# A change to a kernel

A Trainium2 kernel in raw Bass. Each change is traced through the code before it is run; then its result is given, and at the end why.

## The inputs

From the reference program:

~~~python
D_MODEL = 1024
BATCH = 1
SEQ = 512
DEPTH = 2
MIX_W = 768
XATT_HEADS = 4
XATT_DH = 64
XATT_W = XATT_HEADS * XATT_DH
MEM_LEN = 256
CONV_K = 3
ML_HEADS = 6
ML_DH = MIX_W // ML_HEADS
CHUNK = 128
D_IN_CONV = 3 * MIX_W + XATT_W
D_IN_MLSTM = 4 * MIX_W + 2 * ML_HEADS + XATT_W
N_CONV = (DEPTH + 1) // 2
N_MLSTM = DEPTH // 2
N_EXPERTS = 32
N_GROUPS = 8
EXPERTS_PER_GROUP = N_EXPERTS // N_GROUPS
TOP_K = 2
D_FF = 512
MOE_BLOCK = 128
ALPHA = (2.0 * DEPTH) ** 0.25
BETA = (8.0 * DEPTH) ** -0.25
LN_EPS = 1e-5
kernel_name = "hybrid_conv_mlstm_xattn_moe_deepnorm"
_drawn_inputs = setup_inputs
def setup_inputs(seed: int = 0) -> dict:
    key = jax.random.key(seed)
    ks = jax.random.split(key, 20)
    f32 = jnp.float32
    nrm = lambda k, s, sc: jax.random.normal(k, s, f32) * sc
    gate_i = nrm(ks[5], (N_MLSTM, ML_HEADS), 0.1)
    gate_f = jax.random.uniform(ks[6], (N_MLSTM, ML_HEADS), f32, 3.0, 6.0)
    return {
        "x": nrm(ks[0], (BATCH, SEQ, D_MODEL), 1.0),
        "mem": nrm(ks[1], (BATCH, MEM_LEN, D_MODEL), 1.0),
        "conv_w_in": nrm(ks[2], (N_CONV, D_MODEL, D_IN_CONV), D_MODEL ** -0.5),
        "conv_w": nrm(ks[3], (N_CONV, CONV_K, MIX_W), CONV_K ** -0.5),
        "mlstm_w_in": nrm(ks[4], (N_MLSTM, D_MODEL, D_IN_MLSTM), D_MODEL ** -0.5),
        "mlstm_gate_b": jnp.concatenate([gate_i, gate_f], axis=-1),
        "mlstm_norm_g": 1.0 + nrm(ks[7], (N_MLSTM, MIX_W), 0.02),
        "w_kv_mem": nrm(ks[8], (DEPTH, D_MODEL, 2 * XATT_W), D_MODEL ** -0.5),
        "w_out": nrm(ks[9], (DEPTH, MIX_W + XATT_W, D_MODEL), (MIX_W + XATT_W) ** -0.5 * BETA),
        "ln1_g": 1.0 + nrm(ks[10], (DEPTH, D_MODEL), 0.02),
        "ln1_b": nrm(ks[11], (DEPTH, D_MODEL), 0.02),
        "ln2_g": 1.0 + nrm(ks[12], (DEPTH, D_MODEL), 0.02),
        "ln2_b": nrm(ks[13], (DEPTH, D_MODEL), 0.02),
        "router_w": nrm(ks[14], (D_MODEL, N_EXPERTS), D_MODEL ** -0.5),
        "router_b": nrm(ks[15], (N_EXPERTS,), 0.01),
        "w_gate": nrm(ks[16], (DEPTH, N_EXPERTS, D_MODEL, D_FF), D_MODEL ** -0.5),
        "w_up": nrm(ks[17], (DEPTH, N_EXPERTS, D_MODEL, D_FF), D_MODEL ** -0.5),
        "w_down": nrm(ks[18], (DEPTH, N_EXPERTS, D_FF, D_MODEL), D_FF ** -0.5 * BETA),
    }
def setup_inputs(seed=0):
    import zlib
    import numpy as np
    out = dict(_drawn_inputs(seed))
    spreads = {}
    factors = {'mlstm_norm_g': 3.743}
    for name, (base, spread) in spreads.items():
        noise = np.random.default_rng([zlib.crc32(name.encode()), seed]).standard_normal(out[name].shape)
        drawn = base * np.exp(spread * noise) if base else spread * noise
        out[name] = __import__('jax').numpy.asarray(drawn.astype(out[name].dtype))
    for name, factor in factors.items():
        out[name] = (out[name] * factor).astype(out[name].dtype)
    return out
~~~

## The kernel

This version passes the check below. Parts that the changes do not touch are left out, as marked.

~~~python
import concourse.bass as bass
from concourse import mybir
from contextlib import ExitStack
F32 = mybir.dt.float32
F32R = mybir.dt.float32r
BF16 = mybir.dt.bfloat16
I32 = mybir.dt.int32
U32 = mybir.dt.uint32
ALU = mybir.AluOpType
ACT = mybir.ActivationFunctionType
AX = mybir.AxisListType
P = 128
D_MODEL = 1024
SEQ = 512
DEPTH = 2
# ... lines 16 to 23 left out
N_CHUNKS = SEQ // CHUNK
# ... lines 25 to 30 left out
TT = SEQ // P
KT = D_MODEL // P
MT = MEM_LEN // P
BLK = 64
RING = 3
W_UNIT = 4096
W_EXP = 3 * W_UNIT
# ... lines 38 to 57 left out
def build_trunk(nc, x, xT_in, memT_in, conv_slabs, conv_qm, mlstm_w_in, smalls, w_kv_mem, w_out,
                ln1_g, ln1_b, ln2_g, ln2_b, w_pack, out):
    ctx = ExitStack()
    with ctx:
        phase_sems = []
        def sb(name, shape, dt=F32, at=ctx):
            return at.enter_context(nc.sbuf_tensor(name, shape, dt))
        def sem(name, at=ctx):
# ... lines 66 to 74 left out
        ring_at = -(-nc.sbuf_base // 32) * 32
        ring = sb("ring", [P, RING * W_EXP])
        x_sb = sb("x_sb", [P, TT, D_MODEL])
        xT_at = -(-nc.sbuf_base // 32) * 32
# ... lines 79 to 81 left out
        before = sb("before", [P, P], BF16)
        ones_bf = sb("ones_bf", [P, P], BF16)
# ... lines 84 to 110 left out
        bank = [ctx.enter_context(nc.psum_tensor(f"bank{i}", [P, 512], F32)) for i in range(8)]
        R0, R1, R2 = (ring[:, i * W_EXP:(i + 1) * W_EXP] for i in range(RING))
        w_out_sb = R2[:, 0:8192]
        headsT = R2[:, 8192:12288].rearrange("p (k s) -> p k s", k=KT)
# ... lines 115 to 122 left out
        in_w_out = [sem(f"in_w_out{l}") for l in range(DEPTH)]
        in_w_out1 = sem("in_w_out1_first")
        in_slab, in_w = ([sem(f"{n}{i}") for i in range(2)] for n in ("in_slab", "in_w"))
        in_first = [sem(f"in_first{i}") for i in range(4)]
        in_kv, in_qm = [sem(f"in_kv{l}") for l in range(DEPTH)], sem("in_qm")
        in_mem2 = sem("in_mem2")
        in_unit = [None] * DEPTH
        def place_of(kind, e, h=0):
            n = STREAM.index((kind, e, h))
            return PLACE[n % UNITS], n // UNITS
        def unit(i):
            return ring[:, i * W_UNIT:(i + 1) * W_UNIT]
# ... lines 135 to 138 left out
        def load_unit(eng, l, n):
            kind, e, h = STREAM[n]
            at = PLACE[n % UNITS]
            eng.dma_start(unit(at), w_pack[l, e, 2 if kind == "dn" else h]).then_inc(in_unit[l][at], 16)
        def unit_landed(eng, l, kind, e, h=0):
            i, use = place_of(kind, e, h)
            eng.wait_ge(in_unit[l][i], 16 * (use + 1))
        def halves_at(name, shape, hi_at, lo_at):
            return [nc.alloc_sbuf_tensor_at(f"{name}_{part}", shape, F32R, offset=at)
                    for part, at in (("hi", hi_at), ("lo", lo_at))]
        class Attention:
            def __init__(self, tag, at, qmT, kT, v, probs, probsT, vec):
                self.qmT, self.kT, self.v, self.probs, self.probsT = qmT, kT, v, probs, probsT
                self.top, self.total, self.inv = vec
                self.scored, self.maxed, self.exped, self.normed, self.turned, self.copied, self.valued, self.out = (
                    sem(f"att_{n}_{tag}", at) for n in ("scored", "maxed", "exped", "normed", "turned", "copied",
# ... lines 155 to 186 left out
            def dve(self, dve, step, p):
# ... lines 188 to 212 left out
                else:
                    dve.wait_ge(self.valued, p + 1)
                    nc.vector.tensor_copy(headsT[:, 6 + p, :], bank[5][:, :]).then_inc(self.out, 1)
# ... lines 216 to 230 left out
        x2_half = halves_at("x2_half", [P, KT, SEQ], xT_at, ring_at + 4 * 2 * W_EXP)
        w1_half = [halves_at(f"w1_half{i}", [P, KT * P], ring_at + 4 * o, ring_at + 4 * o + 4096)
                   for i, o in enumerate((8192, 10240, 2 * W_EXP + 4096, 2 * W_EXP + 6144))]
        W1_EARLY = 2
        place_at = lambda i: ring_at + 4 * W_UNIT * i
        w_out_raw = [unit(6 + n).rearrange("p (k x) -> p k x", k=KT) for n in range(2)]
        w_out_half = [halves_at(f"w_out_half{n}", [P, KT, 512], place_at(4 - n), place_at(6 + n)) for n in range(2)]
        def conv_blocks(ph, pad, onehot, ln_rows):
            s = lambda n: sem(n, ph)
            slab = [R0[:, i * 3072:(i + 1) * 3072].rearrange("p (j k n) -> p j k n", j=3, k=KT) for i in range(2)]
            w_half = [halves_at(f"w_half{i}", [P, KT, P], ring_at + 4 * (6144 + 2048 * i), ring_at + 4 * (7168 + 2048 * i))
                      for i in range(3)]
            x_half = halves_at("x_half", [P, KT, SEQ], xT_at, ring_at + 4 * W_EXP)
            wkv = R2[:, 0:4096].rearrange("p (k n) -> p k n", k=KT)
            wkv_half = halves_at("wkv_half", [P, KT, 2 * XATT_W], ring_at + 4 * (W_EXP + 4096), ring_at + 4 * 2 * W_EXP)
            mem_half = halves_at("mem_half", [P, KT, MEM_LEN], ring_at + 4 * (2 * W_EXP + 4096), ring_at + 4 * (W_EXP + 10240))
# ... lines 247 to 251 left out
            wide = onehot.rearrange("p t g r -> p (t g r)").bitcast(F32)
# ... lines 253 to 258 left out
            w_hi_ready, w_lo_ready = s("p0_w_hi"), s("p0_w_lo")
# ... lines 260 to 263 left out
            att = Attention("a", ph, qmT, kmT0, vm0, probs, probsT, vec)
            conv = lambda f: [("cg", f), ("xin", f), ("bg", f)]
# ... lines 266 to 271 left out
            pieces = [st for st in units if st[0] in ("cg", "xin", "bg", "qm")]
            split_script = [("W0", 0), ("X", 0), ("W0", 1)] + [("X", k) for k in range(1, KT)] + [("W", 1)]
# ... lines 274 to 296 left out
            def place_free(eng, i):
                if i >= 3:
                    eng.wait_ge(projected, units.index(pieces[i - 3]) + 1)
# ... lines 300 to 306 left out
            def conv_pool(pool):
# ... lines 308 to 313 left out
                nc.gpsimd.memset(ones_bf[:, :], 1.0).then_inc(const_ready, 1)
# ... lines 315 to 341 left out
            def conv_sp(sp):
                def load_slab(f):
                    if f >= 2:
                        sp.wait_ge(w_lo_ready, pieces.index(("bg", f - 2)))
                    sp.dma_start(R0[:, (f % 2) * 3072:(f % 2 + 1) * 3072], conv_slabs[f]).then_inc(in_slab[f % 2], 16)
                def load_first(i, a, b):
                    sp.dma_start(R0[:, a:b], conv_slabs[0, :, a:b]).then_inc(in_first[i], 16)
# ... lines 349 to 364 left out
                sp.wait_ge(projected, units.index(("vm", 0, 1)) + 1)
                sp.dma_start(w_out_sb, w_out[0]).then_inc(in_w_out[0], 16)
                for f in range(3, MIX_W // P):
                    load_slab(f)
            def conv_pe(pe):
# ... lines 370 to 373 left out
                for st in script:
# ... lines 375 to 379 left out
                    else:
# ... lines 381 to 387 left out
                        if st in pieces:
                            i = pieces.index(st)
                            if i:
                                pe.wait_ge(w_lo_ready, i)
# ... lines 392 to 410 left out
            def conv_act(act):
                n = 0
                for st in split_script:
                    kind = st[0]
                    if kind == "W":
                        raw = raw_weights(act, st[1])
                        place_free(act, st[1])
                        nc.scalar.copy(w_half[st[1] % 3][0][:, :, :], raw).then_inc(w_hi_ready, 1)
                    elif kind == "W0":
                        b = st[1]
                        raw = first_weights(act, b)
                        nc.scalar.copy(w_half[0][0][:, 4 * b:4 * b + 4, :], raw).then_inc(first_hi, 1)
                    elif kind == "M":
                        act.wait_ge(in_mem, 16)
                        nc.scalar.copy(mem_half[0][:, :, :], memT).then_inc(kv_hi, 1)
                    elif kind == "K":
                        z = slice(256 * st[1], 256 * st[1] + 256)
                        act.wait_ge(in_kv[0], 16)
                        nc.scalar.copy(wkv_half[0][:, :, z], wkv[:, :, z]).then_inc(kv_hi, 1)
                    elif kind == "X":
# ... lines 431 to 433 left out
                        nc.scalar.copy(x_half[0][:, k, :], x_raw[:, k, :]).then_inc(x_hi_ready, 1)
                    elif kind == "O":
                        k = st[1]
                        if k == 0:
                            act.wait_ge(in_w_out[0], 16)
                        nc.scalar.copy(w_out_half[0][0][:, k, :], w_out_raw[0][:, k, :]).then_inc(out_hi, 1)
                    elif kind in ("S", "T", "V"):
                        att.act(act, kind, st[1])
                    else:
                        if kind in on_act:
# ... lines 444 to 455 left out
                            nc.scalar.copy(dst, o).then_inc(by_act, 1)
                        n += 1
            def conv_dve(dve):
# ... lines 459 to 462 left out
                for st in split_script:
                    kind = st[0]
                    if kind == "W":
                        raw, (hi, lo) = raw_weights(dve, st[1]), w_half[st[1] % 3]
                        dve.wait_ge(w_hi_ready, st[1])
                        nc.vector.tensor_tensor(lo[:, :, :], raw, hi[:, :, :], ALU.subtract).then_inc(w_lo_ready, 1)
                    elif kind == "W0":
# ... lines 470 to 472 left out
                        nc.vector.tensor_tensor(lo[:, z, :], raw, hi[:, z, :], ALU.subtract).then_inc(first_lo, 1)
                    elif kind == "M":
                        dve.wait_ge(kv_hi, 1)
                        nc.vector.tensor_tensor(mem_half[1][:, :, :], memT, mem_half[0][:, :, :], ALU.subtract).then_inc(kv_lo, 1)
                    elif kind == "K":
                        z = slice(256 * st[1], 256 * st[1] + 256)
                        dve.wait_ge(kv_hi, st[1] + 2)
                        nc.vector.tensor_tensor(wkv_half[1][:, :, z], wkv[:, :, z], wkv_half[0][:, :, z],
                                                ALU.subtract).then_inc(kv_lo, 1)
                    elif kind == "X":
                        k = st[1]
                        dve.wait_ge(x_hi_ready, k + 1)
                        nc.vector.tensor_tensor(x_half[1][:, k, :], x_raw[:, k, :], x_half[0][:, k, :],
                                                ALU.subtract).then_inc(x_ready, 1)
# ... lines 487 to 493 left out
                    elif kind in ("xin", "bg"):
# ... lines 495 to 508 left out
                        else:
                            nc.vector.tensor_tensor(headsT[:, f, :], cb, o[:, :], ALU.mult).then_inc(by_dve, 1)
# ... lines 511 to 519 left out
            def heads_valued(eng):
                eng.wait_ge(att.valued, 2)
            def head_ready(eng, k):
                if k < 6:
                    eng.wait_ge(by_dve, 2 * k + 2)
                else:
                    eng.wait_ge(att.out, k - 5)
# ... lines 527 to 538 left out
        def gates_of_picks(mem_l, ready):
# ... lines 540 to 551 left out
            V.tensor_tensor(parts[:, :, 2, :], rest[:, :, :], parts[:, :, 1, :], ALU.subtract).then_inc(ready, 1)
        def out_blocks(l, ph, mem_l, pad, ln_rows, conv, xgT0, ln2_rows, xturned, xcopied, stored, indexed):
            s = lambda n: sem(f"p1_{n}_{l}", ph)
# ... lines 555 to 569 left out
            var_ready, std_ready, inv_ready, normed = s("var"), s("std"), s("inv"), s("normed")
            chosen, counted, first_marked, marked, coded = s("chosen"), s("counted"), s("first"), s("marked"), s("coded")
            CODE_BANK, FIRST_BANK, T_BANK, GW_BANK = bank[1], bank[2:4], bank[6:8], bank[6]
            CODES, PICKED, POS_AT = 2 + PER_GROUP, N_EXPERTS + N_GROUPS, 256
            w_raw, w_half = w_out_raw, w_out_half
            h_half = halves_at(f"heads_half_{l}", [P, KT, SEQ], xT_at, place_at(8))
            logits_of = lambda t: bank[t % 2][:, 0:N_EXPERTS]
            pos_of = lambda t: bank[t % 2][:, POS_AT:POS_AT + PICKED]
            totals = CODE_BANK[:, POS_AT:POS_AT + PICKED]
            def out_sp(sp):
                if conv:
                    conv["taps_done"](sp)
                for row, dst in ((ln1_g, ln_g), (ln1_b, ln_b)):
                    sp.dma_start(dst[:, :], row[l].unsqueeze(0).broadcast_to([P, D_MODEL])).then_inc(in_ln, 16)
                if conv:
# ... lines 585 to 595 left out
                sp.wait_ge(b_done, TT)
# ... lines 597 to 608 stand in the diff
                        pe.wait_ge(summed, t - 1)
# ... lines 610 to 658 left out
                if conv:
# ... lines 660 to 671 stand in the diff
                                 start=True, stop=True).then_inc(gw_summed, 1)
# ... lines 673 to 711 left out
            def out_act(act):
# ... lines 713 to 722 left out
                    nc.scalar.activation(score[:, t, :], logit[:, :], ACT.Sigmoid).then_inc(scored, 1)
# ... lines 724 to 730 stand in the diff
                        nc.scalar.copy(w_half[0][0][:, k, :], w_raw[0][:, k, :])
                    nc.scalar.copy(h_half[0][:, k, :], headsT[:, k, :]).then_inc(hi_ready, 1)
                act.wait_ge(in_w_out[l], 16)
                for k in range(KT):
                    nc.scalar.copy(w_half[1][0][:, k, :], w_raw[1][:, k, :]).then_inc(hi1_ready, 1)
# ... lines 736 to 754 left out
            def out_dve(dve):
# ... lines 756 to 806 left out
                def place(t):
# ... lines 808 to 811 left out
                    V.scalar_tensor_tensor(slot1[:, t, :], pos[:, N_EXPERTS:PICKED], 1.0, taken[:, t, N_EXPERTS:PICKED], ALU.add, ALU.mult)
# ... lines 813 to 819 stand in the diff
                    V.tensor_tensor(h_half[1][:, k, :], headsT[:, k, :], h_half[0][:, k, :], ALU.subtract).then_inc(lo_ready, 1)
                for k in range(KT):
                    dve.wait_ge(hi1_ready, k + 1)
                    V.tensor_tensor(w_half[1][1][:, k, :], w_raw[1][:, k, :], w_half[1][0][:, k, :],
                                    ALU.subtract).then_inc(lo1_ready, 1)
# ... lines 825 to 862 left out
                V.tensor_scalar(tok_of_slot[:, :], idx_f[:, :], -1.0, float(SEQ), ALU.mult, ALU.add).then_inc(indexed, 1)
# ... lines 864 to 882 left out
        def expert_phase(l, mem_l):
# ... lines 884 to 886 left out
            with ph:
                s = lambda n: sem(f"{n}_{l}", ph)
# ... lines 889 to 896 left out
                if l == 0:
                    conv_sp, conv_pool, conv_pe, conv_act, conv_dve, conv = conv_blocks(ph, pad, mem_l["onehot"][:, :, :, :], ln_rows)
                else:
                    conv = None
# ... lines 901 to 925 left out
                LAST = N_EXPERTS - 1
# ... lines 927 to 935 left out
                with nc.Block() as block:
                    @block.sync
                    def _(sp):
                        def unit_free(n):
                            kind, e, h = STREAM[n]
                            if kind == "gu":
                                sp.wait_ge(gu_done, 2 * e + h + 1)
                            else:
                                sp.wait_ge(y_done, e + 1)
                        def vacated(place):
                            unit_free(max(n for n in range(len(STREAM)) if PLACE[n % UNITS] == place))
                        if l == 0:
                            conv_sp(sp)
                        out_sp(sp)
                        for row, dst in ((ln2_g, ln_g), (ln2_b, ln_b)):
                            sp.dma_start(dst[0:1, :], row[l].unsqueeze(0)).then_inc(in_ln, 16)
                        for n in range(UNITS, len(STREAM) - 1):
                            unit_free(n - UNITS)
                            load_unit(sp, l, n)
                        at, _ = place_of("dn", LAST)
                        unit_free(len(STREAM) - 1 - UNITS)
                        for f, done in ((0, in_unit[l][at]), (1, last_dn)):
                            sp.dma_start(down_view(at)[:, f], w_pack[l, LAST, 2].rearrange("p (f c d) -> p f c d", f=2, c=2)[:, f]
                                         ).then_inc(done, 16)
                        if not last_layer:
                            vacated(7)
                            sp.dma_start(wkv, w_kv_mem[1].rearrange("p (k n) -> p k n", k=KT)).then_inc(in_kv[1], 16)
                            vacated(8)
                            sp.dma_start(memT, memT_in.rearrange("p (k m) -> p k m", k=KT)).then_inc(in_mem2, 16)
                            vacated(0)
                            load_mlstm_slab(sp, 0)
                            vacated(1)
                            load_mlstm_slab(sp, 1)
                        later_sp(sp)
                        for i in range(3):
                            sp.wait_ge(scattered[i], 16 * len(range(i, N_GROUPS, 3)))
                        if not last_layer:
                            for t in range(TT):
                                sp.dma_start(x_sb[:, t, :], x2_dram[t * P:(t + 1) * P, :]).then_inc(back[t], 16)
                    @block.gpsimd
                    def _(pool):
                        def gather(g):
                            if g >= 3:
                                pool.wait_ge(scattered[g % 3], 16 * (g // 3))
                            nc.gpsimd.indirect_dma_start(xg[g % 3], None, x1_rows,
                                                         bass.IndirectOffsetOnAxis(ap=tok_of_slot[:, g:g + 1], axis=0),
                                                         bounds_check=SEQ - 1, oob_is_err=False
                                                         ).then_inc(gathered[g % 3], 16)
                        if l == 0:
                            conv_pool(pool)
                        pool.wait_ge(indexed, 1)
                        pool.wait_ge(stored, 16 * TT)
                        pool.wait_ge(xturned, 2)
                        for g in range(3):
                            gather(g)
                        for g in range(N_GROUPS):
                            pool.wait_ge(normed, g + 1)
                            nc.gpsimd.indirect_dma_start(to_rows,
                                                         bass.IndirectOffsetOnAxis(ap=tok_of_slot[:, g:g + 1], axis=0),
                                                         xg[g % 3], None, bounds_check=SEQ - 1, oob_is_err=False
                                                         ).then_inc(scattered[g % 3], 16)
                            if g + 3 < N_GROUPS:
                                gather(g + 3)
                        later_pool(pool)
                    @block.tensor
                    def _(pe):
# ... lines 1002 to 1161 left out
                    def _(act):
# ... lines 1163 to 1213 left out
                    def _(dve):
# ... lines 1215 to 1319 left out
        def later_blocks(l, ph, x1_rows, to_rows, ln_g, ln_b, scattered):
# ... lines 1321 to 1360 left out
            def later_sp(sp):
# ... lines 1362 to 1366 left out
                def step(e, n, b):
                    sp.wait_ge(y_done, n + 1)
                    for h, done in ((0, in_gu1), (1, in_gu1), (2, in_dn1)):
                        sp.dma_start(unit(3 + h), w_pack[l, bass.ds(e, 1), h].rearrange("o p x -> p (o x)")).then_inc(done, 16)
# ... lines 1371 to 1446 left out
            def later_dve(dve):
# ... lines 1448 to 1490 left out
                def after():
                    for t in range(TT):
# ... lines 1493 to 1500 left out
                        V.scalar_tensor_tensor(x, x, m[:, 0:1], ln_g, ALU.subtract, ALU.mult).then_inc(scaled, 1)
# ... lines 1502 to 1508 left out
        def mlstm_phase():
# ... lines 1510 to 1512 left out
            with ph:
                s = lambda n: sem("p4_" + n, ph)
                w_half = w1_half
# ... lines 1516 to 1525 left out
                cols = sb("cols", [P, N_CHUNKS, P], at=ph)
                vec = (sb("att_top1", [P, 16], at=ph), sb("att_sum1", [P, 8], at=ph), sb("att_inv1", [P, 8], at=ph))
                row = lambda i: headsT[0:ML_HEADS, i, :]
                in_gate, log_f, b_row, t_row, decay_out = row(0), row(1), row(2), row(3), headsT[:, 5, :]
                cell = lambda i, n: R0[:, 4096 + i * 784:4096 + i * 784 + ML_HEADS * n].rearrange("p (h d) -> p h d", h=ML_HEADS)
                S, kw, qC, state = cell(1, P), cell(2, P), cell(3, HD), cell(4, HD)
                ex_late = sb("ex_late", [P, 2, ML_HEADS * P], at=ph)
                ex_rows = [take(9240 + ML_HEADS * P * c, ML_HEADS * P) if c < 2 else ex_late[:, c - 2, :] for c in range(N_CHUNKS)]
# ... lines 1534 to 1539 stand in the diff
                std6 = [sb(f"std6_{i}", [P, ML_HEADS], at=ph) for i in range(2)]
                shift6 = [sb(f"shift6_{i}", [P, ML_HEADS], at=ph) for i in range(2)]
# ... lines 1542 to 1547 stand in the diff
                g_abs, g_exp, b_ready, m_ready = s("g_abs"), s("g_exp"), s("b_ready"), s("m_ready")
                rows_ready, cols_turned = s("rows_ready"), s("cols_turned")
                att = Attention("b", ph, qmT, kmT, vm, probs, probsT, vec)
# ... lines 1551 to 1555 left out
                pieces = [st for st in script if st[0] not in ("S", "T", "V", "cols")]
                pieces += [("wide", i) for i in range(8, 12)]
                IN_CELL = len(pieces) - 1
                split_script = [("W", 2)]
                for st in script:
                    if st in pieces and pieces.index(st) + 3 < IN_CELL:
                        split_script.append(("W", pieces.index(st) + 3))
# ... lines 1563 to 1568 stand in the diff
                        return 0
                    return 4 + n // 4 if kind == "wide" else 1 + (n + (6 if kind == "k" else 0)) // 4
                results, ends = [], []
                for i, (kind, n) in enumerate(pieces[:-4]):
                    if kind != "wide":
                        results.append((kind, n, 2 + i % 3, kind != "gates"))
# ... lines 1575 to 1604 left out
                with nc.Block() as block:
                    @block.gpsimd
                    def _(pool):
                        pool_chain.bind(pool)
                        then = pool_chain.then
                        then(nc.gpsimd.memset(row_sel[:, :, :], 0.0))
                        then(nc.gpsimd.affine_select(out=row_sel[:, :, :], in_=row_sel[:, :, :], compare_op=ALU.not_equal,
                                                     fill=1.0, base=0, pattern=[[-1, ML_HEADS], [0, P]], channel_multiplier=1))
                        then(nc.gpsimd.memset(v_aug[:, :, :, ML_DH:HD], 1.0))
                        nc.gpsimd.memset(decay_out[:, :], 0.0).then_inc(consts, 1)
                    @block.sync
                    def _(sp):
                        for i in range(2, len(slabs)):
                            if i == 3:
                                sp.wait_ge(m_ready, 1)
                                sp.dma_start(top_dram.rearrange("c (h p) -> h c p", h=ML_HEADS),
                                             top_row.rearrange("h (c p) -> h c p", c=N_CHUNKS)).then_inc(top_out, 16)
                            if i == len(slabs) - 1:
                                sp.wait_ge(top_out, 16)
                                sp.wait_ge(att.valued, 2)
                                for c in range(N_CHUNKS):
# ... lines 1626 to 1631 stand in the diff
                        i = m = 0
                        for kind, n in script:
                            if kind in ("S", "T", "V"):
                                if (kind, n) == ("S", 0):
                                    read_out(pe, 2)
                                att.pe(pe, kind, n)
                                continue
                            if kind == "cols":
                                pe.wait_ge(rows_ready, 1)
                                pe.wait_ge(consts, 1)
                                pe.wait_ge(att.out, 2)
# ... lines 1643 to 1649 left out
                            if i >= W1_EARLY:
                                pe.wait_ge(w_lo_ready, i + 1 - W1_EARLY)
# ... lines 1652 to 1668 left out
                            else:
                                hi, lo = (a[:, :].rearrange("p (k n) -> p k n", k=2) for a in w_half[i % 4])
                                if n == 0:
                                    pe.wait_ge(att.copied, 8)
# ... lines 1673 to 1692 left out
                    def _(act):
                        act_chain.bind(act)
                        then = act_chain.then
                        def take_out(m):
                            what, n, b, _ = results[m]
# ... lines 1698 to 1724 left out
                        for st in split_script:
                            kind = st[0]
                            if kind in ("S", "T", "V"):
                                att.act(act, kind, st[1])
                                if st == ("S", 0):
                                    gate_rows()
                            elif kind == "E":
# ... lines 1732 to 1738 stand in the diff
                                raw = raw_weights(act, i)
                                if i >= 4:
                                    act.wait_ge(projected, ends[i - 4])
                                for part, of in raw:
                                    last = nc.scalar.copy(of(w_half[i % 4][0]), part)
# ... lines 1744 to 1749 left out
                    def _(dve):
# ... lines 1751 to 1754 left out
                        for st in split_script:
                            kind = st[0]
                            if kind in ("S", "T", "V"):
                                att.dve(dve, kind, st[1])
                            elif kind == "E":
# ... lines 1760 to 1762 left out
                                for h in range(ML_HEADS):
# ... lines 1764 to 1769 stand in the diff
                                V.tensor_copy(decay[:, :, :].rearrange("p h c -> p (h c)"),
                                              bank[5][:, 0:ML_HEADS * N_CHUNKS]).then_inc(cols_read, 1)
                            elif kind == "W":
                                i = st[1]
                                raw, (hi, lo) = raw_weights(dve, i), w_half[i % 4]
                                dve.wait_ge(w_hi_ready, i + 1 - W1_EARLY)
                                for part, of in raw:
                                    last = V.tensor_tensor(of(lo), part, of(hi), ALU.subtract)
                                last.then_inc(w_lo_ready, 1)
# ... lines 1779 to 1812 left out
                            elif st[1] == 3:
                                for t in range(TT):
                                    dve.wait_ge(projected, ended(m))
                                    V.tensor_copy(v_aug[:, t, 0:4, 0:ML_DH],
                                                  bank[results[m][2]][:, :].rearrange("p (h d) -> p h d", h=4)).then_inc(by_dve, 1)
# ... lines 1818 to 1829 stand in the diff
            by_2 = lambda a: a[:, :].rearrange("p (k n) -> p k n", k=2)
            s = lambda n: sem("p5_" + n, ph)
            w_hi, w_lo, o_done, o_out = s("w_hi"), s("w_lo"), s("o_done"), s("o_out")
            weighed = s("weighed")
            k_turned, k_weighed, inter, intra, added = s("k_turned"), s("k_weighed"), s("inter"), s("intra"), s("added")
# ... lines 1835 to 1841 stand in the diff
            with nc.Block() as block:
# ... lines 1843 to 1850 stand in the diff
                    o_steps = [(c, k) for c in range(N_CHUNKS) for k in range(KT)]
                    def open_gates(n):
                        for _ in range(n):
                            c, k = o_steps.pop(0)
                            if c and k == 0:
                                pe.wait_ge(o_out, c)
# ... lines 1857 to 1863 left out
                            if k == KT - 1:
                                last.then_inc(o_done, 1)
                    def front(c, fill):
# ... lines 1867 to 1873 left out
                        if c < N_CHUNKS - 1:
                            if c:
                                pe.wait_ge(k_weighed, c)
# ... lines 1877 to 1879 left out
                    def turn_out(c):
                        pe.wait_ge(h_ready, c + 1)
                        if c < N_CHUNKS - 1:
                            pe.wait_ge(added, 2 * min(c + 2, N_CHUNKS))
                        for h in range(ML_HEADS):
# ... lines 1885 to 1895 stand in the diff
                            pe.wait_ge(inter_read, 2 * c - 2 + i)
# ... lines 1897 to 1900 left out
                    def within(c):
                        pe.wait_ge(weighed, c + 1)
# ... lines 1903 to 1910 left out
                    def update(c):
                        pe.wait_ge(k_weighed, c + 1)
                        pe.wait_ge(weighed, c + 1)
# ... lines 1914 to 1923 left out
                    for c in range(1, N_CHUNKS - 1):
# ... lines 1925 to 1931 left out
                        turn_out(c - 1)
                    with_state(N_CHUNKS - 1, 0)
                    open_gates(4)
# ... lines 1935 to 1945 stand in the diff
                        act.wait_ge(h_turned, c + 1)
                        for i in range(1 if c == N_CHUNKS - 1 else 2):
                            for j in range(3):
                                h = 3 * i + j
                                last = nc.scalar.mul(headsT[:, h, c * P:(c + 1) * P], turned_into(c)[i][:, j, :], norm_g_sb[:, h:h + 1])
                            last.then_inc(h_out, 1)
                    def normalise(c, step):
                        act.wait_ge(shifted, step)
                        for h in range(3, ML_HEADS):
                            last = nc.scalar.activation(hh[c % 2][:, h, :], hh[c % 2][:, h, :], ACT.Identity,
                                                        bias=shift6[c % 2][:, h:h + 1], scale=std6[c % 2][:, h:h + 1])
                        last.then_inc(normed6, 1)
                    def gate(c):
# ... lines 1959 to 1964 stand in the diff
                        gate(c)
                        if 0 < c < N_CHUNKS - 1:
                            write_out(c - 1)
                        act.wait_ge(var6, c + 1)
                        nc.scalar.activation(std6[c % 2][:, :], mv6[c % 2][:, :, 1], ACT.Sqrt, bias=eps_col[:, :]).then_inc(std_done, 1)
                    normalise(N_CHUNKS - 1, 2)
                    write_out(N_CHUNKS - 2)
                    write_out(N_CHUNKS - 1)
                @block.vector
                def _(dve):
# ... lines 1975 to 1979 left out
                    def weigh_keys(c):
# ... lines 1981 to 1985 left out
                        last.then_inc(k_weighed, 1)
                    def weigh_scores(c):
# ... lines 1988 to 1992 left out
                        last.then_inc(weighed, 1)
# ... lines 1994 to 2039 left out
                    def open_heads(c, a, b):
                        dve.wait_ge(o_out, c + 1)
# ... lines 2042 to 2052 left out
                    def norm_last_two():
# ... lines 2054 to 2063 left out
                        for j in range(3):
                            V.tensor_scalar(headsT[:, 3 + j, c * P:(c + 1) * P], turned_into(c)[1][:, j, :], norm_g_sb[:, 3 + j:4 + j],
                                            None, ALU.mult)
                    weigh_keys(0)
# ... lines 2068 to 2073 stand in the diff
                            set_shift(c - 1)
                        elif c:
# ... lines 2076 to 2090 left out
def kernel(**inputs):
# ... lines 2092 to 2118 left out
        at = 320 + DEPTH * KT * i
# ... lines 2120 to 2131 left out
    for name in _INS:
        a = _np.ascontiguousarray(laid[name])
        arrays[f"in_{name}"] = a
        args.append(nc.dram_tensor(f"in_{name}", a.shape, mybir.dt.from_np(a.dtype), kind="ExternalInput").ap())
# ... lines 2136 to 2139 left out
~~~

## The check

Each version is built for the chip and then run in the instruction-level simulator with its race detector on. The run must end, and the outputs must be finite and agree with the reference within bounds. A version can fail by a data race, a semaphore race, a deadlock, NaN or inf, wrong values, a read of memory that it has not written, or a refusal by the build. The simulator fills memory that was never written with NaN and refuses most reads of bytes that still belong to an earlier tile.

## Change 1, to the kernel above

~~~diff
--- before.py
+++ after.py
@@ -597,12 +597,13 @@
                 for n in (6, 7, 8):
                     load_unit(sp, l, n)
             def out_pe(pe):
+                first_ks = range(KT if conv else 6)
                 def project(o, n, t, k, first=False):
                     (w_hi, w_lo), (h_hi, h_lo) = ((a[:, k, :] for a in w_half[n]), (a[:, k, t * P:(t + 1) * P] for a in h_half))
                     for i, (a, b) in enumerate(((h_hi, w_hi), (h_lo, w_hi), (h_hi, w_lo))):
                         if first and i == 0:
                             continue
-                        last = nc.tensor.matmul(o[:, :], a, b, start=(k == 0 and i == 0), stop=(k == KT - 1 and i == 2))
+                        last = nc.tensor.matmul(o[:, :], a, b, start=(k == 0 and i == 0), stop=(k == (KT if n else len(first_ks)) - 1 and i == 2))
                     return last
                 def second(t, ks):
                     if ks[0] == 0 and t >= 2:
@@ -660,12 +661,13 @@
                     conv["all_read"](pe)
                 pe.wait_ge(hi_ready, 1)
                 for t in range(TT):
-                    nc.tensor.matmul(bank[t][:, :], h_half[0][:, 0, t * P:(t + 1) * P], w_half[0][0][:, 0, :], start=True, stop=False)
-                for k in range(KT):
+                    nc.tensor.matmul(bank[t][:, :], h_half[0][:, 0, t * P:(t + 1) * P], w_half[0][0][:, 0, :],
+                                     start=bool(conv), stop=False)
+                for k in first_ks:
                     pe.wait_ge(lo_ready, k + 1)
                     for t in range(TT):
                         last = project(bank[t], 0, t, k, first=k == 0)
-                        if k == KT - 1:
+                        if k == first_ks[-1]:
                             last.then_inc(a_done, 1)
                 pe.wait_ge(gw_ready, 1)
                 nc.tensor.matmul(GW_BANK[:, :], ones_f[:, :], gw[:, :, :, :].rearrange("p m k e -> p (m k e)"),
@@ -724,7 +726,7 @@
                 act.wait_ge(in_w_out[0] if l == 0 else in_w_out1, 16)
                 if conv:
                     conv["products_done"](act)
-                for k in range(KT):
+                for k in range(KT if conv else 6):
                     if conv:
                         conv["head_ready"](act, k)
                     else:
@@ -813,7 +815,7 @@
                     V.tensor_tensor(first_rows[:, t, :, :], pos1[:, t, 0:2].unsqueeze(2).broadcast_to([P, 2, BLK]),
                                     row1_of_block[:, :].unsqueeze(1).broadcast_to([P, 2, BLK]), ALU.is_equal).then_inc(first_marked, 1)
                 dve.wait_ge(in_w_out[0] if l == 0 else in_w_out1, 16)
-                for k in range(KT):
+                for k in range(KT if conv else 6):
                     dve.wait_ge(hi_ready, k + 1)
                     if not conv:
                         V.tensor_tensor(w_half[0][1][:, k, :], w_raw[0][:, k, :], w_half[0][0][:, k, :], ALU.subtract)
@@ -1534,6 +1536,11 @@
                 ex = [a.rearrange("p (h d) -> p h d", h=ML_HEADS) for a in ex_rows]
                 hh = [a.rearrange("p (h d) -> p h d", h=ML_HEADS) for a in (
                     qmT[:, :, :].rearrange("p j s -> p (j s)")[:, 0:ML_HEADS * P], R0[:, 0:ML_HEADS * P])]
+                att_w = halves_at("att_w", [P, 2, 512], ring_at + 4 * 2048, ring_at + 4 * 1024)
+                att_w_raw = R0[:, 1024:2048].rearrange("p (k x) -> p k x", k=2)
+                att_hi = [nc.alloc_sbuf_tensor_at(f"att_hi{j}", [P, SEQ], F32R, offset=ring_at + 4 * at)
+                          for j, at in enumerate((W_EXP + 10776, 4096))]
+                att_half = halves_at("att_half", [P, 2, SEQ], xT_at + 4 * 6 * SEQ, place_at(8) + 4 * 6 * SEQ)
                 den = sb("den", [P, ML_HEADS], at=ph)
                 stat6 = sb("stat6", [P, ML_HEADS, 6], at=ph)
                 mv6 = [sb(f"mv6_{i}", [P, ML_HEADS, 2], at=ph) for i in range(2)]
@@ -1542,6 +1549,7 @@
                 decay = pos_or_none[:, :, :].rearrange("p t e -> p (t e)")[:, 0:ML_HEADS * N_CHUNKS].rearrange(
                     "p (h c) -> p h c", h=ML_HEADS)
                 consts, cols_read = s("consts"), s("cols_read")
+                in_att_w, att_hi_ready = s("in_att_w"), s("att_hi")
                 top_out, in_top, compared, exped = s("top_out"), s("in_top"), s("compared"), s("exped")
                 w_hi_ready, w_lo_ready = s("w_hi"), s("w_lo")
                 projected, by_act, by_dve = s("projected"), s("by_act"), s("by_dve")
@@ -1563,6 +1571,8 @@
                     split_script.append(st)
                     if st[0] == "wide" and 2 <= st[1] < 2 + N_CHUNKS:
                         split_script.append(("E", st[1] - 2))
+                    if st == ("wide", 6):
+                        split_script.append(("R", 0))
                 def slab_of(i):
                     kind, n = pieces[i]
                     if kind in ("gates", "qm"):
@@ -1626,6 +1636,8 @@
                                     sp.dma_start(ex_rows[c], top_dram[c].unsqueeze(0).broadcast_to([P, ML_HEADS * P])).then_inc(in_top, 16)
                             sp.wait_ge(w_lo_ready, max(j for j in range(len(pieces)) if slab_of(j) == i - 2) + 1 - W1_EARLY)
                             load_mlstm_slab(sp, i)
+                        sp.wait_ge(w_lo_ready, pieces.index(("wide", 9)) + 1 - W1_EARLY)
+                        sp.dma_start(att_w_raw, w_out[1, :, 6 * 512:8 * 512].rearrange("p (k x) -> p k x", k=2)).then_inc(in_att_w, 16)
                     @block.tensor
                     def _(pe):
                         x_hi, x_lo = x2_half
@@ -1732,7 +1744,12 @@
                                 c = st[1]
                                 act.wait_ge(compared, c + 1)
                                 nc.scalar.activation(ex[c], ex[c], ACT.Exp, scale=-1.0).then_inc(exped, 1)
-                            elif kind == "cols":
+                                if c == N_CHUNKS - 1:
+                                    act.wait_ge(att.out, 2)
+                                    act.wait_ge(w_lo_ready, pieces.index(("wide", 4)) + 1 - W1_EARLY)
+                                    for j in range(2):
+                                        nc.scalar.copy(att_hi[j][:, :], headsT[:, 6 + j, :]).then_inc(att_hi_ready, 1)
+                            elif kind in ("cols", "R"):
                                 continue
                             elif kind == "W":
                                 i = st[1]
@@ -1764,6 +1781,10 @@
                                     last = V.scalar_tensor_tensor(ex[c][:, h, :], ex[c][:, h, :], cols[:, c, 32 + h:33 + h],
                                                                   future_big[:, :], ALU.subtract, ALU.max)
                                 last.then_inc(compared, 1)
+                            elif kind == "R":
+                                for j in range(2):
+                                    dve.wait_ge(att_hi_ready, j + 1)
+                                    V.tensor_tensor(att_half[1][:, j, :], headsT[:, 6 + j, :], att_hi[j][:, :], ALU.subtract)
                             elif kind == "cols":
                                 dve.wait_ge(cols_turned, 1)
                                 V.tensor_copy(cols[:, :, :].rearrange("p c x -> p (c x)"), bank[7][:, :])
@@ -1818,12 +1839,14 @@
                                     m += 1
                 cell_phase(ph, locals_of=dict(qT=qT, kT=kT, v_aug=v_aug, ogate=ogate, row_sel=row_sel, cols=cols, top_row=top_row,
                                               ex=ex, S=S, kw=kw, qC=qC, state=state, den=den, stat6=stat6, mv6=mv6, std6=std6, shift6=shift6,
+                                              att_w=att_w, att_w_raw=att_w_raw, att_hi=att_hi, att_half=att_half, in_att_w=in_att_w,
                                               decay=decay, hh=hh, split_in_cell=(IN_CELL, raw_weights(None, IN_CELL)[0][0])))
         def cell_phase(ph, locals_of):
             d = locals_of
             qT, kT, v_aug, ogate, row_sel, cols, top_row = (d[n] for n in ("qT", "kT", "v_aug", "ogate", "row_sel", "cols", "top_row"))
             ex, S, kw, qC, state, den = (d[n] for n in ("ex", "S", "kw", "qC", "state", "den"))
             stat6, mv6, std6, shift6, decay, hh = (d[n] for n in ("stat6", "mv6", "std6", "shift6", "decay", "hh"))
+            att_w, att_w_raw, att_hi, att_half, in_att_w = (d[n] for n in ("att_w", "att_w_raw", "att_hi", "att_half", "in_att_w"))
             HD = ML_DH + 1
             last_piece, last_raw = d["split_in_cell"]
             o_half = [w1_half[(last_piece - 3 + q) % 4] for q in range(4)]
@@ -1835,7 +1858,8 @@
             updated, state_ready, var6, std_done = s("updated"), s("state_ready"), s("var6"), s("std_done")
             h_ready, h_turned, h_out, inter_read = s("h_ready"), s("h_turned"), s("h_out"), s("inter_read")
             scored, shifted, normed6 = s("scored"), s("shifted"), s("normed6")
-            turned_into = lambda c: pair(2 if c == N_CHUNKS - 1 else 4, P)
+            att_w_hi, att_w_lo = s("att_w_hi"), s("att_w_lo")
+            turned_into = lambda c: pair(6 if c == N_CHUNKS - 1 else 4, P)
             third = lambda w: bank[6][:, 0:3 * w].rearrange("p (h d) -> p h d", h=3)
             pair = lambda b, w: [bank[b + i][:, 0:3 * w].rearrange("p (h d) -> p h d", h=3) for i in range(2)]
             W_COL, EM_COL, WS_COL = 0, 64, 96
@@ -1843,8 +1867,13 @@
                 @block.sync
                 def _(sp):
                     sp.wait_ge(o_done, N_CHUNKS)
-                    for n in range(2):
-                        sp.dma_start(unit(6 + n), w_out[1, :, n * W_UNIT:(n + 1) * W_UNIT]).then_inc(in_w_out[1] if n else in_w_out1, 16)
+                    sp.dma_start(unit(6)[:, 0:6 * 512], w_out[1, :, 0:6 * 512]).then_inc(in_w_out1, 16)
+                    sp.dma_start(unit(7), w_out[1, :, W_UNIT:2 * W_UNIT]).then_inc(in_w_out[1], 16)
+                @block.gpsimd
+                def _(pool):
+                    pool.wait_ge(o_done, N_CHUNKS)
+                    for j in range(2):
+                        nc.gpsimd.tensor_copy(att_half[0][:, j, :], att_hi[j][:, :])
                 @block.tensor
                 def _(pe):
                     x_hi, x_lo = x2_half
@@ -1885,11 +1914,14 @@
                             if c == N_CHUNKS - 1 and h == 3:
                                 last.then_inc(h_turned, 1)
                                 pe.wait_ge(h_ready, c + 2)
+                                pe.wait_ge(o_out, N_CHUNKS)
                             last = nc.tensor.transpose(turned_into(c)[h // 3][:, h % 3, :], hh[c % 2][:, h, :], ident[:, :])
                         last.then_inc(h_turned, 1)
-                    def keep_warm(n):
-                        for _ in range(n):
-                            nc.tensor.matmul(bank[6][:, 0:P], ones_bf[:, :], ones_bf[:, :], start=True, stop=True)
+                    def attended(j, tiles):
+                        for t in tiles:
+                            h_hi, h_lo = att_hi[j][:, t * P:(t + 1) * P], att_half[1][:, j, t * P:(t + 1) * P]
+                            for i, (a, w) in enumerate(((h_hi, att_w[0]), (h_lo, att_w[0]), (h_hi, att_w[1]))):
+                                nc.tensor.matmul(bank[t][:, :], a, w[:, j, :], start=(j == 0 and i == 0), stop=False)
                     def with_state(c, i):
                         pe.wait_ge(state_ready, c)
                         if 2 * c - 2 + i:
@@ -1935,11 +1967,15 @@
                     within(N_CHUNKS - 1)
                     with_state(N_CHUNKS - 1, 1)
                     open_gates(4)
+                    pe.wait_ge(att_w_lo, 1)
+                    pe.wait_ge(weighed, N_CHUNKS)
+                    pe.wait_ge(k_weighed, N_CHUNKS - 1)
+                    attended(0, range(TT))
+                    attended(1, range(2))
+                    turn_out(N_CHUNKS - 2)
                     pe.wait_ge(inter_read, 2 * N_CHUNKS - 2)
-                    keep_warm(56)
-                    turn_out(N_CHUNKS - 2)
                     turn_out(N_CHUNKS - 1)
-                    keep_warm(14)
+                    attended(1, range(2, TT))
                 @block.scalar
                 def _(act):
                     def write_out(c):
@@ -1959,6 +1995,8 @@
                         act.wait_ge(o_done, c + 1)
                         nc.scalar.activation(ogate[:, c, 256:768], bank[7][:, :], ACT.Sigmoid).then_inc(o_out, 1)
                     nc.scalar.copy(by_2(o_half[3][0]), last_raw).then_inc(w_hi, 1)
+                    act.wait_ge(in_att_w, 16)
+                    nc.scalar.copy(att_w[0][:, :, :], att_w_raw).then_inc(att_w_hi, 1)
                     for c in range(N_CHUNKS):
                         if c == N_CHUNKS - 1:
                             normalise(c - 1, 1)
@@ -2068,6 +2106,8 @@
                     weigh_scores(0)
                     dve.wait_ge(w_hi, 1)
                     V.tensor_tensor(by_2(o_half[3][1]), last_raw, by_2(o_half[3][0]), ALU.subtract).then_inc(w_lo, 1)
+                    dve.wait_ge(att_w_hi, 1)
+                    V.tensor_tensor(att_w[1][:, :, :], att_w_raw, att_w[0][:, :, :], ALU.subtract).then_inc(att_w_lo, 1)
                     for c in range(N_CHUNKS):
                         sums_and_state(c)
                         if c == N_CHUNKS - 1:
~~~

### Trace

1. The hunks in order.
 - `out_pe`: `first_ks` is 8 k for conv and 6 otherwise; the stop flag follows it.
 - Opening matmuls on `bank[t]` take `start=bool(conv)`; `a_done` moves to `first_ks[-1]`.
 - `out_act` and `out_dve`: first loop is 6 long without conv.
 - mLSTM phase: tensors `att_w`, `att_w_raw`, `att_hi`, `att_half`; semaphores `in_att_w`, `att_hi`; script entry `("R", 0)` after wide 6; a DMA after the slabs; ACT copies in E 3; DVE subtraction in R.
 - Cell phase: `turned_into` last is `pair(6)`; w_out DMA shortened; a Pool block; `attended` replaces `keep_warm`; ACT and DVE split `att_w`.

2. Sums in `out_pe`, layer 1. The opening matmul gives k=0 hi·hi and `project(first=True)` skips it; k runs 0..5, stop at k=5, i=2. The missing k=6,7 come from `attended`, three products each on `bank[t]`, with `start` only at j=0, i=0. All four banks get j=0 in `attended(0, range(TT))`, and j=1 in `range(2)` plus `range(2, TT)`. So each bank gets 8×3 products once. The Trainium skill says a matmul without `first_mm` adds where the written bit is set, and the start matmul covers all 128 partitions and 512 columns. The partial sum survives provided nothing else writes banks 0–3 in between; whatever precedes `out_pe` in the layer-1 expert block is not printed.

3. Counts. `hi_ready` and `lo_ready` now end at 6 in layer 1; the PE waits printed reach `k + 1` = 6. The second half uses `hi1_ready`/`lo1_ready`, still 8. Any further wait on `lo_ready` in lines left out cannot be checked.

4. Second half, n=1, needs `h_half` at k=6,7. `h_half` hi is at `xT_at`, so k=6 starts at `xT_at + 4 * 6 * SEQ`, exactly `att_half[0]`; lo at `place_at(8)` plus the same offset is `att_half[1]`. Hi is written by Pool, lo by DVE in R. SBUF operands suit both engines. Both writers lie in earlier blocks.

5. Does the Pool copy overwrite `x2_half` hi while PE reads it? The o projections read it; `pool.wait_ge(o_done, N_CHUNKS)` requires the last k of chunk 3, and the skill says matmuls complete in order. Closed.

6. `att_half[1]` occupies floats 35840..36864, and `headsT` is 32768..36864, so it is `headsT[6:8]` in place. ACT copies `headsT` first, and DVE waits `att_hi_ready` at j+1. `write_out` touches heads 0..5 only; layer 1 no longer reads rows 6,7 raw. Closed.

7. `att_hi[0]` is R1 10776..11288. The `ex_rows` entries take 9240..10008 and 10008..10776, so it begins at their end. The remaining 1512 floats are too few for two more 768-float rows, which fits the existence of `ex_late`; other tenants of this tail are not printed.

8. `att_hi[1]` is ring 4096..4608. `cell(1)` begins at 4880, so no cell tensor overlaps. It is unit 1, though: does a slab live there? `slab_of` gives wide 4..7 slab 5; a slab waits for slab i-2, so odd slabs use unit 1. Wide 4 is 2×512 = 1024 floats, apparently at 4096..5120. ACT waits `w_lo_ready` for wide 4; slab 6 goes to unit 0. W for wide 4 stands at wide 1, before E 3 after wide 5, so DVE reaches it without ACT's E 3. R after wide 6 waits on ACT's E 3, earlier in the script. No cycle.

9. `att_w_raw` is R0 1024..2048, the place of wide 9 in slab 6. SP waits for wide 9's lo; its W is appended at wide 6, so it occurs. `att_w` hi at 2048..3072 is wide 10's place, split in the earlier block (wide 7 appends it); lo overwrites raw in place. Wide 11 at 3072..4096 and `hh[1]` at 0..768 stay clear. ACT waits `in_att_w` 16, DVE waits `att_w_hi`, PE waits `att_w_lo`. The w_out slice 6*512:8*512 matches k=6,7 of half 0. Closed.

10. The shorter DMA fills `unit(6)[:, 0:6 * 512]`; the layer-1 readers take `w_raw[0][:, k]` for k<6. Unwritten k=6,7 halves of `w_half[0]` have no reader there. `in_w_out1` still reaches 16.

11. Banks 0–3 before `attended`. It waits `weighed` 4 and `k_weighed` 3; `with_state(3, ..)` already waited `state_ready` 3, behind all three updates. Which banks hold scores, turned keys and updates is left out. Could intra results be in 2,3? `turn_out`, writing banks 4,5, waits `added` 8 for c=2, which indicates intra is in 4,5. `third` is `bank[6]`, and the removed `keep_warm` on bank 6 sat behind `inter_read` 6, so inter is in bank 6. `attended` may precede that wait.

12. `turned_into(3)` is now banks 6,7. Bank 6: `inter_read` 6 still precedes `turn_out(N_CHUNKS - 1)`, the call that writes it. Bank 7: `gate` reads it and increments `o_out`; the new `pe.wait_ge(o_out, N_CHUNKS)` stands before the h=3 transpose, first into bank 7. Readers use the lambda, so ACT reads bank 6 and DVE bank 7. `attended(1, range(2, TT))` uses banks 2,3, apart from them.

13. Deadlock in the cell? `gate(3)` itself waits only for `o_done` 4, issued before; ACT reaches it behind `normalise(2, 1)`, whose `shifted` wait follows DVE's `sums_and_state(3)`, fed by matmuls that PE also issues before. `within(3)` already needed `weighed` 4 and `update(2)` `k_weighed` 3, so those waits add no new dependency. ACT's `in_att_w` depends on an SP DMA issued in the previous block. DVE's `att_w_hi` follows `w_hi`, in ACT's order. No cycle.

14. No printed line gives a fault. The riskiest access is the bank 7 transpose, closed by the `o_out` wait, followed by the carried sums in banks 0–3, covered by `weighed`, `k_weighed` and `state_ready`. Residual doubt lies in omitted bank assignments and waits. The forecast is that the version passes.

Verdict before the run: it passes the check (chance of passing: 82 in 100).

### Result

The version read memory that it had not written, or went out of bounds.

~~~text
RuntimeError: Attempt to read data for sbuf tensor heads_half_1_hi_7012 (id: 138) accessed memory that's potentially conflicting with
  - att_half_hi_5300 (line 147, 
~~~

## Trying a fix

The message, cut after "(line 147,", says that a read through `heads_half_1_hi` met bytes still belonging to `att_half_hi`. The change's `att_half = halves_at("att_half", ...)` makes new tensors at `xT_at + 4 * 6 * SEQ` and `place_at(8) + 4 * 6 * SEQ`: exactly rows 6 and 7 of `h_half`. Pool writes the hi rows through `att_half[0]`. In layer 1, `out_act` and `out_dve` now stop at row 5, so `h_half` never takes those rows over; the second half's `project` reads them at k=6. The addresses agree, the owning tensors do not. The lo half has the same slip. A repair needs one tensor pair for writer and reader, made before both, as `w_out_half` is; writing the rows again in `out_blocks` would undo the change.

~~~diff
--- before.py
+++ after.py
@@ -236,4 +236,5 @@
         w_out_raw = [unit(6 + n).rearrange("p (k x) -> p k x", k=KT) for n in range(2)]
         w_out_half = [halves_at(f"w_out_half{n}", [P, KT, 512], place_at(4 - n), place_at(6 + n)) for n in range(2)]
+        heads_half_both = halves_at("heads_half", [P, KT, SEQ], xT_at, place_at(8))
         def conv_blocks(ph, pad, onehot, ln_rows):
             s = lambda n: sem(n, ph)
@@ -573,5 +574,5 @@
             CODES, PICKED, POS_AT = 2 + PER_GROUP, N_EXPERTS + N_GROUPS, 256
             w_raw, w_half = w_out_raw, w_out_half
-            h_half = halves_at(f"heads_half_{l}", [P, KT, SEQ], xT_at, place_at(8))
+            h_half = heads_half_both
             logits_of = lambda t: bank[t % 2][:, 0:N_EXPERTS]
             pos_of = lambda t: bank[t % 2][:, POS_AT:POS_AT + PICKED]
@@ -1541,5 +1542,5 @@
                 att_hi = [nc.alloc_sbuf_tensor_at(f"att_hi{j}", [P, SEQ], F32R, offset=ring_at + 4 * at)
                           for j, at in enumerate((W_EXP + 10776, 4096))]
-                att_half = halves_at("att_half", [P, 2, SEQ], xT_at + 4 * 6 * SEQ, place_at(8) + 4 * 6 * SEQ)
+                att_half = [a[:, 6:8, :] for a in heads_half_both]
                 den = sb("den", [P, ML_HEADS], at=ph)
                 stat6 = sb("stat6", [P, ML_HEADS, 6], at=ph)
~~~

Rows 6 and 7 are now written and read through the same tensors in both halves, at unchanged addresses. Layer 0 writes all eight rows before reading them, so sharing the pair there should be harmless, as it is for `w_out_half`. No space, wait or count changes. The remaining risk is a fault hidden behind the refused read: a later wait on a left-out line, or wrong sums in banks 0 to 3. A pass is likely. Chance of passing: 85 in 100.

The patched version passed the check.

The run confirms that the refused read is gone and the outputs agree; no chip ran the patched version. The first try's reader, "the second half's `project`", rests partly on left-out lines. The patch only quiets the check: the same instructions reach the same addresses with the same waits. It gives up just the separate tensor pair per layer. The same lines move the hi and the lo half, so neither was tested alone, and the printed part of the message names only the hi half.

## Why change 1 failed

The rule comes from the check: most reads must go through the tensor to which the bytes belong, and for them an equal address is not enough. Before the change, the eight-trip loops in `out_act` and `out_dve` wrote every k through `h_half`, the name later read. Only the checker objects: the code puts the wanted values at the read addresses, in an earlier block. A chip was not run.

The trace in hindsight. Step 4 went wrong. It found that k=6 "starts at `xT_at + 4 * 6 * SEQ`, exactly `att_half[0]`", and was content with equal addresses and earlier writers. It assumed that bytes written under one name may be read under another, although the check "refuses most reads of bytes that still belong to an earlier tile". Following the shortened `for k in range(KT if conv else 6)` to `h_half` would have shown two rows without a writer under the name that n=1 needs.

Step 10 asked about the unwritten k=6,7 of `w_half[0]`, rightly finding no reader. The same question about `h_half` has a reader. Step 14's "No printed line gives a fault" falls with step 4. On addresses and on the order of the writers step 4 holds, which is why the patched version needed no new wait or offset.

To carry over. When a change moves part of a buffer's writes to a second tensor allocated at the same offset, check that every later read goes through the tensor that wrote those bytes last; under this check matching addresses do not suffice, and views of one allocation do.
